# A change to a kernel

A Trainium2 kernel in Tile. Each change is traced through the code before it is run; then its result is given, and at the end why.

## The inputs

From the reference program:

~~~python
D_MODEL = 1024
BATCH = 1
SEQ = 1024
DEPTH = 1
GRID_W = 64
CTX_LEN = 256
LRU_WIDTH = 1024
LRU_HEADS = 8
LRU_HEAD_DIM = LRU_WIDTH // LRU_HEADS
LRU_C = 8.0
CONV_WIDTH = 4
CONV_PAD_LEFT = 2
CONV_PAD_RIGHT = CONV_WIDTH - 1 - CONV_PAD_LEFT
FOURIER_WIDTH = 512
FOURIER_GROUPS = 4
FOURIER_GROUP_DIM = FOURIER_WIDTH // FOURIER_GROUPS
N_BRANCHES = 2
IN_COLS = 2 * LRU_WIDTH + FOURIER_WIDTH + N_BRANCHES * D_MODEL
D_FF = 4 * D_MODEL
N_MOD = 6
EPS = 1e-6
POS_MAX_PERIOD = 10000.0
kernel_name = "hybrid_rglru_fnet_dit_block"
_drawn_inputs = setup_inputs
def setup_inputs(seed: int = 0) -> dict:
    key = jax.random.key(seed)
    ks = jax.random.split(key, 24)
    f32 = jnp.float32
    nrm = lambda k, shape, fan_in: jax.random.normal(k, shape, f32) * (fan_in ** -0.5)
    u = jax.random.uniform(ks[12], (DEPTH, 2, LRU_WIDTH), f32, minval=0.9, maxval=0.999)
    s = u ** (1.0 / LRU_C)
    lam = jnp.log(s) - jnp.log1p(-s)
    return {
        "x": jax.random.normal(ks[0], (BATCH, SEQ, D_MODEL), f32),
        "c": jax.random.normal(ks[1], (BATCH, D_MODEL), f32),
        "ctx": jax.random.normal(ks[2], (BATCH, CTX_LEN, D_MODEL), f32),
        "c_ctx": jax.random.normal(ks[3], (D_MODEL,), f32),
        "w_mod": nrm(ks[4], (DEPTH, D_MODEL, N_MOD * D_MODEL), D_MODEL),
        "b_mod": 0.01 * jax.random.normal(ks[5], (DEPTH, N_MOD * D_MODEL), f32),
        "g_mix": 1.0 + 0.05 * jax.random.normal(ks[6], (DEPTH, D_MODEL), f32),
        "w_in": nrm(ks[7], (DEPTH, D_MODEL, IN_COLS), D_MODEL),
        "conv_w": nrm(ks[8], (DEPTH, CONV_WIDTH, LRU_WIDTH), CONV_WIDTH),
        "conv_b": 0.01 * jax.random.normal(ks[9], (DEPTH, LRU_WIDTH), f32),
        "w_a": nrm(ks[10], (DEPTH, 2, LRU_HEADS, LRU_HEAD_DIM, LRU_HEAD_DIM), LRU_HEAD_DIM),
        "b_a": 0.01 * jax.random.normal(ks[11], (DEPTH, 2, LRU_WIDTH), f32),
        "w_x": nrm(ks[13], (DEPTH, 2, LRU_HEADS, LRU_HEAD_DIM, LRU_HEAD_DIM), LRU_HEAD_DIM),
        "b_x": 0.01 * jax.random.normal(ks[14], (DEPTH, 2, LRU_WIDTH), f32),
        "lam": lam,
        "w_lru_out": nrm(ks[15], (DEPTH, LRU_WIDTH, D_MODEL), LRU_WIDTH),
        "w_f_out": nrm(ks[16], (DEPTH, FOURIER_WIDTH, D_MODEL), FOURIER_WIDTH),
        "w_out": nrm(ks[17], (DEPTH, D_MODEL, D_MODEL), D_MODEL),
        "g_mlp": 1.0 + 0.05 * jax.random.normal(ks[18], (DEPTH, D_MODEL), f32),
        "w1": nrm(ks[19], (DEPTH, D_MODEL, D_FF), D_MODEL),
        "w2": nrm(ks[20], (DEPTH, D_FF, D_MODEL), D_FF),
        "g_final": 1.0 + 0.05 * jax.random.normal(ks[21], (D_MODEL,), f32),
    }
def setup_inputs(seed=0):
    import zlib
    import numpy as np
    out = dict(_drawn_inputs(seed))
    spreads = {}
    factors = {'conv_b': 4.135, 'b_a': 55.934, 'b_x': 22.208}
    for name, (base, spread) in spreads.items():
        noise = np.random.default_rng([zlib.crc32(name.encode()), seed]).standard_normal(out[name].shape)
        drawn = base * np.exp(spread * noise) if base else spread * noise
        out[name] = __import__('jax').numpy.asarray(drawn.astype(out[name].dtype))
    for name, factor in factors.items():
        out[name] = (out[name] * factor).astype(out[name].dtype)
    return out
~~~

## The kernel

This version passes the check below. Parts that the changes do not touch are left out, as marked.

~~~python
import math
from contextlib import ExitStack, contextmanager
import numpy as np
import concourse.bass as bass
import concourse.tile as tile
from concourse import mybir
from concourse._compat import with_exitstack
from concourse.masks import make_identity
F32 = mybir.dt.float32
F32R = mybir.dt.float32r
BF16 = mybir.dt.bfloat16
I32 = mybir.dt.int32
AF = mybir.ActivationFunctionType
ALU = mybir.AluOpType
P = 128
D = 1024
T = 1024
TC = 256
TL = T + TC
KT = 8
FF = 4096
HB = 512
NK = 258
PAGE = 1032
EPS = 1e-6
PRIO = 600
GC0 = math.sqrt(2.0 / math.pi)
GC1 = GC0 * 0.044715
V_C, V_CC, V_GMIX, V_GMLP, V_CW, V_CB, V_BA, V_BX, V_LAM = 0, 8, 16, 24, 32, 64, 72, 88, 104
V_SH1, V_SC1, V_SH2, V_SC2 = 120, 128, 136, 144
NV = 152
WIN_UY, WIN_UF, WIN_GA, WIN_GB = 8, 16, 20, 28
def f32(ap):
    return ap.bitcast(F32)
@with_exitstack
def block_kernel(es: ExitStack, tc: tile.TileContext, a, out):
    nc = tc.nc
    V, S, PE = nc.vector, nc.scalar, nc.tensor
    dma = nc.sync.dma_start
    const = es.enter_context(tc.tile_pool(name="const", bufs=1))
    wp = es.enter_context(tc.tile_pool(name="wp", bufs=4))
    sm = es.enter_context(tc.tile_pool(name="sm", bufs=4))
    pg = es.enter_context(tc.tile_pool(name="pg", bufs=24))
    psum = es.enter_context(tc.tile_pool(name="psum", bufs=3, space=bass.MemoryType.PSUM))
    dram = es.enter_context(tc.tile_pool(name="dram", bufs=1, space=bass.MemoryType.DRAM))
    uid = [0]
    def nm(s):
        uid[0] += 1
        return f"{s}_{uid[0]}"
    def page(shape, dt=F32, pool=None, tag="s"):
        return (pool or pg).tile(shape, dt, tag=tag, name=nm("pg"))
    def mm_ps():
        return psum.tile([P, 1024], F32, tag="mm", name=nm("mm"))
    def sm_ps():
        return psum.tile([P, HB], F32, tag="sm", name=nm("smp"), bufs=2)
    def wr_tile():
        return wp.tile([P, 1024], F32, tag="wr", name=nm("wr"))
    def tiny(w, dt=F32):
        return sm.tile([P, 32], dt, tag="tiny", name=nm("tiny"), bufs=12)[:, 0:w]
    def split(src, hi, lo):
        return S.activation(hi, src, AF.Copy), V.tensor_tensor(lo, src, f32(hi), ALU.subtract)
    @contextmanager
    def after(*ops):
        with ExitStack() as st:
            for o in ops:
                st.enter_context(tc.issue_after(o.ins))
            yield
    class Stream:
        def __init__(self, items):
            self.items, self.raw, self.done, self.i = items, [], [], 0
        def take(self, prio=PRIO):
            if prio is not None:
                with tc.high_priority(offset=prio):
                    self.ahead()
            w = self.done[self.i]
            self.done[self.i] = None
            self.i += 1
            return w
        def ahead(self, split_to=None, load_to=None):
            while len(self.raw) < min(self.i + 4 if load_to is None else load_to, len(self.items)):
                src, shape = self.items[len(self.raw)]
                r = wr_tile()[:, 0:shape[1] * shape[2]]
                dma(r, src)
                self.raw.append(r)
            while len(self.done) < min(self.i + 3 if split_to is None else split_to, len(self.items)):
                j = len(self.done)
                r, shape = self.raw[j], self.items[j][1]
                h, l = (wp.tile([P, 1024], F32R, tag=t, name=nm(t), bufs=n)[:, 0:shape[1] * shape[2]]
                        for t, n in (("wh", 3), ("wl", 3)))
                if shape[1] == 5:
                    V.tensor_tensor(r[:, 256:512], r[:, 0:256], r[:, 256:512], ALU.add)
                    V.scalar_tensor_tensor(r[:, 0:256], r[:, 0:256], 2.0, r[:, 256:512], ALU.mult, ALU.subtract)
                split(r, h, l)
                self.done.append([t.rearrange("p (a b) -> p a b", b=shape[2]) for t in (h, l)])
    W8 = (P, KT, P)
    order = [(a["win"][WIN_UF + g], W8) for g in range(4)]
    order += [(a["win"][WIN_GA + m], W8) for m in range(KT - 1)]
    order += [(a["win"][0], W8), (a["win"][WIN_GA + KT - 1], W8)]
    for h in range(KT):
        order.append((a["wg"][h], (P, 4, P)))
        if h + 1 < KT:
            order.append((a["win"][h + 1], W8))
        order += [(a["win"][WIN_UY + h], W8), (a["wf"][h], (P, 5, P)), (a["win"][WIN_GB + h], W8)]
    order += [(a["wlo"][m], W8) for m in range(KT)]
    order += [(a["w1"][f], W8) for f in range(FF // P)]
    weights = Stream(order)
    def passes(w, x):
        return ((w[0], x[0]), (w[0], x[1]), (w[1], x[0]))
    ident = const.tile([P, P], F32, name="ident")
    make_identity(nc, ident)
    ones = const.tile([P, 1], F32, name="ones")
    V.memset(ones, 1.0)
    eps = const.tile([P, 1], F32, name="eps")
    V.memset(eps, EPS)
    pv = const.tile([P, NV], F32, name="pv")
    half = const.tile([P, 48], F32, name="half")
    def col(i, t=pv):
        return t[:, i:i + 1]
    def prep_vectors():
        for r0, n in ((0, 120), (120, 32)):
            raw = wr_tile()[:, 0:P]
            dma(raw[0:n], a["vecs"][r0:r0 + n])
            ps = sm_ps()
            PE.transpose(ps[:, 0:n], raw[0:n], ident[0:n, 0:n])
            V.tensor_copy(pv[:, r0:r0 + n], ps[:, 0:n])
        t = tiny(16)
        S.activation(t, pv[:, 0:16], AF.Tanh, scale=0.5)
        V.scalar_tensor_tensor(t, t, 1.0, pv[:, 0:16], ALU.add, ALU.mult)
        V.tensor_scalar(silu, t, 0.5, None, ALU.mult)
        V.tensor_scalar(half[:, 0:32], pv[:, V_BA:V_BA + 32], 0.5, None, ALU.mult)
        t2 = tiny(16)
        V.tensor_scalar(t2[:, 0:8], pv[:, V_SC1:V_SC1 + 8], 1.0, None, ALU.add)
        V.tensor_tensor(gb[:, 0:8], t2[:, 0:8], pv[:, V_GMIX:V_GMIX + 8], ALU.mult)
        V.tensor_scalar(t2[:, 8:16], pv[:, V_SC2:V_SC2 + 8], 1.0, None, ALU.add)
        V.tensor_tensor(gb[:, 8:16], t2[:, 8:16], pv[:, V_GMLP:V_GMLP + 8], ALU.mult)
    silu = const.tile([P, 16], F32, name="silu")
    gb = const.tile([P, 16], F32, name="gb")
    lneg = const.tile([P, 16], F32, name="lneg")
    lhalf = const.tile([P, 16], F32, name="lhalf")
    def prep_lam():
        lam = pv[:, V_LAM:V_LAM + 16]
        ab, z, d, s2, acc = tiny(16), tiny(16), tiny(16), tiny(16), tiny(16)
        V.scalar_tensor_tensor(ab, lam, -1.0, lam, ALU.mult, ALU.max)
        S.activation(z, ab, AF.Exp, scale=-1.0)
        V.tensor_scalar(d, z, 2.0, None, ALU.add)
        V.reciprocal(d, d)
        V.tensor_tensor(z, z, d, ALU.mult)
        V.tensor_tensor(s2, z, z, ALU.mult)
        V.tensor_scalar(acc, s2, 1.0 / 17, 1.0 / 15, ALU.mult, ALU.add)
        for k in (13, 11, 9, 7, 5, 3, 1):
            V.tensor_tensor(acc, acc, s2, ALU.mult)
            V.tensor_scalar(acc, acc, 1.0 / k, None, ALU.add)
        V.tensor_tensor(acc, acc, z, ALU.mult)
        V.tensor_scalar(d, lam, -1.0, 0.0, ALU.mult, ALU.max)
        V.scalar_tensor_tensor(acc, acc, 2.0, d, ALU.mult, ALU.add)
        V.tensor_scalar(lneg, acc, -4.0, None, ALU.mult)
        V.tensor_scalar(lhalf, acc, -2.0, None, ALU.mult)
    def rstd(ss):
        r = tiny(ss.shape[1])
        S.activation(r, ss, AF.Sqrt, scale=1.0 / D, bias=eps)
        V.reciprocal(r, r)
        return r
    def square_sum(src, dst):
        j = sm.tile([P, 1024], BF16, tag="jk", name=nm("jk"), bufs=2)
        S.activation(j[:, 0:src.shape[1]], src, AF.Square, accum_out=dst)
    ga_d = dram.tile([KT, P, T], F32, name="ga_d")
    z_d = dram.tile([KT, P, T], F32, name="z_d")
    gt_d = dram.tile([2, D], F32, name="gt_d")
    gyb_d = dram.tile([KT, P, T], F32, name="gyb_d")
    mod = const.tile([P, 64], F32, name="mod")
    M_SH1, M_GS1, M_SHC, M_GSC, M_SH2, M_GS2 = 0, 8, 16, 24, 32, 40
    gacc, nacc = const.tile([P, D], F32, name="gacc"), [0]
    def gemv_load(kp, new):
        wm = [new([P, 2, 4 * P]) for _ in range(4)]
        for i in range(4):
            dma(wm[i], a["wm0"][kp, :, 2 * i:2 * i + 2, :])
        return wm
    def gemv_acc(wm, which, acc=None, ks=range(KT)):
        if acc is None:
            acc = gacc[:, 4 * P * (nacc[0] % 2):4 * P * (nacc[0] % 2 + 1)]
            nacc[0] += 1
        for k in ks:
            sc = col(8 * which + k, silu)
            w = wm[k // 2][:, k % 2, :]
            if k == 0:
                V.tensor_scalar(acc, w, sc, None, ALU.mult)
            else:
                V.scalar_tensor_tensor(acc, w, sc, acc, ALU.mult, ALU.add)
        return acc
    def gemv_cols(kp, which, acc, ps=None):
        ps = sm_ps() if ps is None else ps
        for j in range(4):
            PE.matmul(ps[:, j:j + 1], acc[:, P * j:P * (j + 1)], ones, start=True, stop=True)
        b, kt = (M_SH1, M_SHC)[which] + 2 * kp, 2 * kp
        d = mod[:, b + 8:b + 10]
        V.tensor_tensor(mod[:, b:b + 2], ps[:, 0:4:2], pv[:, V_SH1 + kt:V_SH1 + kt + 2], ALU.add)
        V.tensor_tensor(d, ps[:, 1:4:2], pv[:, V_GMIX + kt:V_GMIX + kt + 2], ALU.mult)
        V.tensor_tensor(d, d, gb[:, kt:kt + 2], ALU.add)
    class Gemvs:
        def __init__(self):
            self.order, self.k, self.acc = [1, 2, 0, 3], 0, gacc
        def steps(self, n, last=None):
            if self.k == KT:
                self.reduce()
            with after(*([last] if last else [])):
                for k in range(self.k, self.k + n):
                    w = wr_tile()
                    dma(w, a["wm1"][k, :, self.order[0] * D:(self.order[0] + 1) * D])
                    if k == 0:
                        V.tensor_scalar(self.acc, w, col(k, silu), None, ALU.mult)
                    else:
                        V.scalar_tensor_tensor(self.acc, w, col(k, silu), self.acc, ALU.mult, ALU.add)
                    self.k = k + 1
        def reduce(self):
            c0 = self.order.pop(0)
            self.k = 0
            if c0 in (0, 3):
                self.rows(c0 // 3)
            else:
                self.cols(c0)
        def rows(self, i):
            br = wr_tile()
            dma(br[0:1], a["brow"][i:i + 1])
            for h in range(2):
                s = slice(h * HB, (h + 1) * HB)
                ps = sm_ps()
                PE.matmul(ps[0:1], ones, self.acc[:, s], start=True, stop=True)
                V.tensor_tensor(br[0:1, s], br[0:1, s], ps[0:1], ALU.add)
            dma(gt_d[i:i + 1], br[0:1])
        def cols(self, c0):
            ps = sm_ps()
            for k in range(KT):
                PE.matmul(ps[:, k:k + 1], self.acc[:, k * P:(k + 1) * P], ones, start=True, stop=True)
            if c0 == 1:
                V.tensor_tensor(mod[:, M_SH2:M_SH2 + 8], ps[:, 0:8], pv[:, V_SH2:V_SH2 + 8], ALU.add)
            else:
                d = mod[:, M_GS2:M_GS2 + 8]
                V.tensor_tensor(d, ps[:, 0:8], pv[:, V_GMLP:V_GMLP + 8], ALU.mult)
                V.tensor_tensor(d, d, gb[:, 8:16], ALU.add)
    gv = Gemvs()
    hT = [[page([P, T], F32R) for _ in range(2)] for _ in range(KT)]
    hC, ab = [], []
    a64 = const.tile([P, 2, 2, NK], F32R, tag="gt", name="a64")
    def lat_mm(ps, w, k):
        for i, (l, r) in enumerate(passes(w, hT[k])):
            for h in range(2):
                PE.matmul(ps[:, h * HB:(h + 1) * HB], l[:, k, :], r[:, h * HB:(h + 1) * HB],
                          start=k == 0 and i == 0, stop=k == KT - 1 and i == 2)
    def mm_lat(prio=PRIO):
        w = weights.take(prio)
        ps = mm_ps()
        for k in range(KT):
            lat_mm(ps, w, k)
        return ps
    with tc.tile_pool(name="xp", bufs=16, reuse_waits="tile") as xp:
        def xpage(shape, dt=F32):
            return page(shape, dt, xp, "x")
        er, ersel, ec2 = xpage([16, HB]), xpage([16, T]), xpage([P, HB])
        prep_vectors()
        for t, n in ((er, "er"), (ersel, "sel"), (ec2, "ec2")):
            dma(t, a[n])
        ers, selr = xpage([16, 2, HB], F32R), xpage([16, T], F32R)
        V.tensor_copy(selr, ersel)
        split(er, ers[:, 0], ers[:, 1])
        xs, ss, pos = [], tiny(8), []
        for i in range(KT):
            xs.append(xpage([P, D]))
            dma(xs[i], a["x"][i * P:(i + 1) * P])
        wm = [gemv_load(0, page)]
        weights.ahead(0, 3)
        wm.append(gemv_load(1, page))
        for i in range(KT):
            if i < 6:
                if i % 2 == 0:
                    ps = mm_ps()
                pos.append(ps[:, (i % 2) * HB:(i % 2 + 1) * HB])
            else:
                pos.append(sm_ps())
            for j in range(2):
                PE.matmul(pos[i], selr[:, i * P:(i + 1) * P], ers[:, j], start=j == 0, stop=j == 1)
        rs = []
        def add_pos(i):
            V.tensor_tensor(xs[i][:, 0:HB], xs[i][:, 0:HB], pos[i], ALU.add)
            V.tensor_tensor(xs[i][:, HB:D], xs[i][:, HB:D], ec2, ALU.add)
            square_sum(xs[i], ss[:, i:i + 1])
            rs.append(tiny(1))
            S.activation(rs[i], ss[:, i:i + 1], AF.Sqrt, scale=1.0 / D, bias=eps)
        def normalise(i):
            V.reciprocal(rs[i], rs[i])
            if i % 2 == 0 or i == KT - 1:
                S.activation(xs[i], xs[i], AF.Copy, scale=rs[i])
            else:
                V.tensor_scalar(xs[i], xs[i], rs[i], None, ALU.mult)
        def transposed(kt):
            pss = [sm_ps() for _ in range(2)]
            for h in range(2):
                for i in range(4):
                    PE.transpose(pss[h][:, i * P:(i + 1) * P], xs[4 * h + i][:, kt * P:(kt + 1) * P], ident)
            return pss
        def modulate(kt, pss, between=None):
            hf = xpage([P, T])
            for h in range(2):
                s = slice(h * HB, (h + 1) * HB)
                S.activation(hf[:, s], pss[h], AF.Identity, scale=col(M_GS1 + kt, mod), bias=col(M_SH1 + kt, mod))
                if between:
                    split(hf[:, s], *(t[:, s] for t in hT[kt]))
                    between(h)
            if not between:
                split(hf, *hT[kt])
        with tc.manual_schedule(engines={mybir.EngineType.PE, mybir.EngineType.DVE, mybir.EngineType.Activation}):
# ... lines 311 to 333 left out
            def uf_mm(kt, gs=range(3)):
                for g in gs:
                    lat_mm(psf[g], wuf[g], kt)
# ... lines 337 to 356 left out
        def merge_gate(m, new=xpage):
            ps = mm_lat()
            g = new([P, T])
            S.activation(g, ps, AF.Tanh, scale=0.5)
            dma(ga_d[m], g)
        dcs = sm.tile([P, 130], F32, tag="dcs", name="dcs", bufs=1)
        dma(dcs, a["dcs"])
        dch = sm.tile([P, 130], F32R, tag="dch", name="dch", bufs=1)
        dcl = sm.tile([P, 130], F32R, tag="dcl", name="dcl", bufs=1)
        split(dcs, dch, dcl)
        tab = []
        def load_tab(i):
            r = page([P, 2, 2, NK], F32, xp, "x")
            dma(r, a["tab"][i])
            h, l = page([P, 2, 2, NK], F32R, xp, "x"), page([P, 2, 2, NK], F32R, xp, "x")
            split(r, h, l)
            tab.append((h, l, r))
        e256 = sm.tile([P, 2, 2], F32, tag="e256", name="e256", bufs=1)
        pq = [[page([P, 4, 256], F32R, xp, "x") for _ in range(2)] for _ in range(2)]
        p64 = sm.tile([P, 4, 4], F32, tag="p64", name="p64", bufs=1)
        def fourier_in(psu):
            u = xpage([P, T])
            S.activation(u, psu, AF.Copy)
            return u
# ... lines 381 to 411 left out
        def load_ctx():
            sc_ = tiny(2)
            for i in range(2):
                xt = xpage([P, D])
                dma(xt, a["ctx"][i * P:(i + 1) * P])
                square_sum(xt, sc_[:, i:i + 1])
                xcn.append(xt)
            r = rstd(sc_)
            for i in range(2):
                S.activation(xcn[i], xcn[i], AF.Copy, scale=r[:, i:i + 1])
        def ctx_in(kt):
            ps = sm_ps()
            for i in range(2):
                PE.transpose(ps[:, i * P:(i + 1) * P], xcn[i][:, kt * P:(kt + 1) * P], ident)
            hf = sm.tile([P, TC], F32, tag="jk", name=nm("hfc"), bufs=2)
            S.activation(hf, ps[:, 0:TC], AF.Identity, scale=col(M_GSC + kt, mod), bias=col(M_SHC + kt, mod))
            split(hf, hC[kt // 4][0][:, kt % 4, :], hC[kt // 4][1][:, kt % 4, :])
# ... lines 429 to 441 left out
        for kt in range(0, KT, 2):
# ... lines 443 to 452 left out
        es256 = sm.tile([P, 3], F32, tag="es256", name="es256", bufs=1)
        V.tensor_copy(es256[:, 0:2], pse[:, 0:2])
        V.tensor_copy(es256[0:4, 2:3], pse[0:4, 2:3])
        ps = mm_ps()
# ... lines 457 to 485 left out
    with tc.tile_pool(name="lp", bufs=14, reuse_waits="tile") as lp:
        def lt(dt=F32, n=TL):
            return lp.tile([P, n], dt, tag="l" if n == TL else "t", name=nm("l"), bufs=12 if n == TL else 2)
        def conv(hd):
            w = weights.take()
            ps, pc = mm_ps(), sm_ps()
            for k in range(KT):
                lat_mm(ps, w, k)
                for i, (l, r) in enumerate(passes(w, hC[k // 4])):
                    PE.matmul(pc[:, 0:TC], l[:, k, :], r[:, k % 4, :],
                              start=k == 0 and i == 0, stop=k == KT - 1 and i == 2)
            with tc.high_priority(offset=150):
                return conv_out(hd, ps, pc)
        def conv_out(hd, ps, pc):
            xc = lt()
            for src, o0, n in ((ps, 0, T), (pc, T, TC)):
                dst = xc[:, o0:o0 + n]
                S.activation(dst, src[:, 0:n], AF.Identity, scale=col(V_CW + 16 + hd), bias=col(V_CB + hd))
                for k, d0, d1, s0 in ((0, 2, n, 0), (1, 1, n, 0), (3, 0, n - 1, 1)):
                    V.scalar_tensor_tensor(dst[:, d0:d1], src[:, s0:s0 + d1 - d0], col(V_CW + 8 * k + hd),
                                           dst[:, d0:d1], ALU.mult, ALU.add)
            xh, xl = lt(F32R), lt(F32R)
            split(xc, xh, xl)
            return xc, xh, xl
# ... lines 510 to 553 left out
        def gelu_out(hd, y):
            ps = mm_lat(PRIO if hd + 1 < KT else None)
            t = lt(n=T)
            S.activation(t, ps, AF.Square, scale=math.sqrt(GC1))
            V.scalar_tensor_tensor(t, t, GC0, ps, ALU.add, ALU.mult)
            S.activation(t, t, AF.Tanh)
            V.scalar_tensor_tensor(t, t, 1.0, ps, ALU.add, ALU.mult)
            V.scalar_tensor_tensor(t, t, 0.5, y, ALU.mult, ALU.mult)
            if hd + 1 < KT:
                dma(z_d[hd], t)
            return t
        def fourier_out(m):
# ... lines 566 to 571 left out
            for s in range(2):
                ps = mm_ps()
                for par in range(2):
                    o = ps[:, par * HB:par * HB + NK]
                    n = 0
                    for ct in range(2):
                        t = ab[2 * s + ct]
                        w = [x[:, 2 * (1 - s) + ct, :] for x in w5]
                        for l, r in passes(w, (t[:, 0, par, :], t[:, 1, par, :])):
                            PE.matmul(o, l, r, start=n == 0, stop=s == 1 and n == 5)
                            n += 1
                    if s == 0:
                        w = [x[:, 4, :] for x in w5]
                        for i, (l, r) in enumerate(passes(w, (a64[:, 0, par, :], a64[:, 1, par, :]))):
                            PE.matmul(o, l, r, start=False, stop=i == 2)
                uv.append(ps)
            U, W = uv
            yb = lt(n=T)
            lo, hi = (slice(0, 513, 2), slice(1, 512, 2)), (slice(1022, 513, -2), slice(1023, 512, -2))
            ulo, uhi = (slice(0, 257), slice(HB, HB + 256)), (slice(1, 256), slice(HB, HB + 256))
            with tc.high_priority(offset=150):
                for p in range(2):
                    S.activation(yb[:, lo[p]], U[:, ulo[p]], AF.Copy)
                    S.activation(yb[:, hi[p]], U[:, uhi[p]], AF.Copy)
                for p in range(2):
                    V.tensor_tensor(yb[:, lo[p]], yb[:, lo[p]], W[:, ulo[p]], ALU.subtract)
                    V.tensor_tensor(yb[:, hi[p]], yb[:, hi[p]], W[:, uhi[p]], ALU.add)
            g = lt(n=T)
            if prio is None:
                w = weights.take(prio)
                pss = [sm_ps() for _ in range(2)]
                for k in range(KT):
                    for i, (l, r) in enumerate(passes(w, hT[k])):
                        for h in range(2):
                            PE.matmul(pss[h], l[:, k, :], r[:, h * HB:(h + 1) * HB],
                                      start=k == 0 and i == 0, stop=k == KT - 1 and i == 2)
                weights.ahead()
                for h in range(2):
                    S.activation(g[:, h * HB:(h + 1) * HB], pss[h], AF.Tanh, scale=0.5)
            else:
                S.activation(g, mm_lat(prio), AF.Tanh, scale=0.5)
            V.scalar_tensor_tensor(yb, g, 1.0, yb, ALU.add, ALU.mult)
            dma(gyb_d[m], yb)
        def load_z(k):
            hi, lo = page([P, T], F32R), page([P, T], F32R)
            r = wr_tile()
            dma(r, z_d[k])
            split(r, hi, lo)
            return hi, lo
        z = []
        cur = conv(0)
        merge_gate(KT - 1, lambda shape: lt(n=T))
        for hd in range(KT):
            y, last = gates(hd, *cur)
            if hd + 1 < KT:
                cur = conv(hd + 1)
            else:
                z += [load_z(k) for k in range(2)]
            t = gelu_out(hd, y)
            if hd + 1 < KT:
                gv.steps(4, last)
            fourier_out(hd)
        z += [load_z(k) for k in range(2, 4)]
        hi, lo = page([P, T], F32R), page([P, T], F32R)
        split(t, hi, lo)
        zlast = (hi, lo)
    with tc.tile_pool(name="yp", bufs=17, reuse_waits="tile") as yp:
        def ypage(shape, dt=F32):
            return page(shape, dt, yp, "y")
        z += [load_z(k) for k in range(4, KT - 1)]
        z.append(zlast)
        gt = const.tile([P, D], F32, tag="gt", name="gt1")
        dma(gt, gt_d[0].partition_broadcast(P))
        def load_split(src, hi, lo, gate=None):
            r = wr_tile()[:, 0:src.shape[1]]
            dma(r, src)
            if gate is not None:
                V.tensor_tensor(r, r, gate, ALU.mult)
            split(r, hi, lo)
        def load_wo(dh, k):
            s = slice(dh * HB, (dh + 1) * HB)
            t = (page if dh else ypage)([P, 2, HB], F32R)
            load_split(a["w_out"][k * P:(k + 1) * P, s], t[:, 0], t[:, 1])
            return t
        merged, wo = [], [[], []]
        def merge_mm(ps, w, k0, k1):
            for k in range(k0, k1):
                for i, (l, r) in enumerate(passes(w, z[k])):
                    for h in range(2):
                        PE.matmul(ps[:, h * HB:(h + 1) * HB], l[:, k, :], r[:, h * HB:(h + 1) * HB],
                                  start=k == 0 and i == 0, stop=k == KT - 1 and i == 2)
        def merge_out(m, ps):
            gm, gy = (wr_tile() for _ in range(2))
            dma(gm, ga_d[m])
            dma(gy, gyb_d[m])
            V.scalar_tensor_tensor(gm, gm, 1.0, ps, ALU.add, ALU.mult)
            V.tensor_tensor(gy, gy, gm, ALU.add)
            pool = page if m < 4 else ypage
            hi, lo = pool([P, T], F32R), pool([P, T], F32R)
            S.activation(hi, gy, AF.Copy, scale=0.5)
            V.scalar_tensor_tensor(lo, gy, 0.5, f32(hi), ALU.mult, ALU.subtract)
            merged.append((hi, lo))
        pss, ws = [mm_ps() for _ in range(2)], [weights.take() for _ in range(2)]
        for k0, k1 in ((0, 4), (4, 8)):
            for ps, w in zip(pss, ws):
                merge_mm(ps, w, k0, k1)
        for m in range(KT):
            if m >= 2:
                pss.append(mm_ps())
                merge_mm(pss[m], weights.take(), 0, KT)
            merge_out(m, pss[m])
            if m >= 4:
                wo[0] += [load_wo(0, 2 * (m - 4) + k) for k in range(2)]
        x2 = [page([P, D]) for _ in range(KT)]
        h2 = [[None] * KT for _ in range(2)]
        ss2 = tiny(8)
        xn = [None] * KT
        def norm_tile(i):
            square_sum(x2[i], ss2[:, i:i + 1])
            r = rstd(ss2[:, i:i + 1])
            xn[i] = ypage([P, D])
            V.tensor_scalar(xn[i], x2[i], r, None, ALU.mult)
        def norm_half(h):
            for kt in range(KT):
                ps = sm_ps()
                for i in range(4):
                    PE.transpose(ps[:, i * P:(i + 1) * P], xn[4 * h + i][:, kt * P:(kt + 1) * P], ident)
                hf = sm.tile([P, HB], F32, tag="jk", name=nm("hf"), bufs=2)
                if kt % 2:
                    V.tensor_scalar(hf, ps, col(M_GS2 + kt, mod), col(M_SH2 + kt, mod), ALU.mult, ALU.add)
                else:
                    S.activation(hf, ps, AF.Identity, scale=col(M_GS2 + kt, mod), bias=col(M_SH2 + kt, mod))
                t = (page if h else ypage)([P, 2, HB], F32R)
                split(hf, t[:, 0], t[:, 1])
                h2[h][kt] = t
        def out_mm(ps, dh, i, k0, k1):
            for k in range(k0, k1):
                m = [t[:, i * P:(i + 1) * P] for t in merged[k]]
                for j, (l, r) in enumerate(passes(m, (wo[dh][k][:, 0], wo[dh][k][:, 1]))):
                    PE.matmul(ps, l, r, start=k == 0 and j == 0, stop=k == KT - 1 and j == 2)
        for i in range(KT):
            dma(x2[i], a["x"][i * P:(i + 1) * P])
        for dh in range(2):
            s = slice(dh * HB, (dh + 1) * HB)
            pss = []
            def out_ps():
                t = mm_ps()
                pss.extend([t[:, 0:HB], t[:, HB:2 * HB]])
            if dh == 0:
                out_ps()
                for k0, k1 in ((0, 7), (7, 8)):
                    for i in range(2):
                        out_mm(pss[i], dh, i, k0, k1)
            for i in range(KT):
                if i >= len(pss):
                    out_ps()
                if dh or i >= 2:
                    out_mm(pss[i], dh, i, 0, KT)
                g = sm.tile([P, HB], F32, tag="jk", name=nm("g"), bufs=2)
                if dh == 0:
                    pos = page([P, D])
                    dma(pos, a["pos"][i * P:(i + 1) * P])
                    V.tensor_tensor(x2[i], x2[i], pos, ALU.add)
                    if i % 2 == 0:
                        gv.steps(1)
                    if i >= 2:
                        wo[1].append(load_wo(1, i - 2))
                    if i == KT - 1:
                        wo[1] += [load_wo(1, k) for k in (6, 7)]
                with tc.high_priority(offset=150 if dh else 0):
                    V.tensor_tensor(g, pss[i], gt[:, s], ALU.mult)
                    V.tensor_tensor(x2[i][:, s], x2[i][:, s], g, ALU.add)
                if dh == 1:
                    norm_tile(i)
                    if i == 3:
                        norm_half(0)
        gv.reduce()
        norm_half(1)
        gt2 = const.tile([P, D], F32, tag="gt", name="gt2")
        dma(gt2, gt_d[1].partition_broadcast(P))
        def ff1(ps, w, h):
            for k in range(KT):
                for i, (l, r) in enumerate(passes(w, (h2[h][k][:, 0], h2[h][k][:, 1]))):
                    PE.matmul(ps[:, h * HB:(h + 1) * HB], l[:, k, :], r,
                              start=k == 0 and i == 0, stop=k == KT - 1 and i == 2)
        def act(ps):
            r = ypage([P, T])
            S.activation(r, ps, AF.Relu)
            hi, lo = ypage([P, T], F32R), ypage([P, T], F32R)
            S.activation(hi, r, AF.Square)
            V.tensor_tensor(r, r, r, ALU.mult)
            V.tensor_tensor(lo, r, f32(hi), ALU.subtract)
            return hi, lo
        def load_w2(f):
            hi, lo = page([P, D], F32R), page([P, D], F32R)
            load_split(a["w2"][f * P:(f + 1) * P], hi, lo, gt2)
            return hi, lo
        def ff2(ps, i, f0, f1, hs=(0, 1)):
            for f in range(f0, f1):
                l2 = [t[:, i * P:(i + 1) * P] for t in av[f]]
                for j, (l, r) in enumerate(passes(l2, wv[f])):
                    for h in hs:
                        PE.matmul(ps[h], l, r[:, h * HB:(h + 1) * HB],
                                  start=f == 0 and j == 0, stop=f == CH - 1 and j == 2)
        def halves(ps):
            return ps[:, 0:HB], ps[:, HB:2 * HB]
        def finish(i):
            square_sum(x2[i], ssf[:, i:i + 1])
            r = rstd(ssf[:, i:i + 1])
            V.scalar_tensor_tensor(x2[i], x2[i], r, gfin, ALU.mult, ALU.mult)
            dma(out[i * P:(i + 1) * P], x2[i])
        CH = 4
        NC = FF // P // CH
        ssf = tiny(8)
        for c in range(NC):
            av, wv = [], []
            if c == 0:
                ws, pss = [weights.take() for _ in range(3)], [mm_ps() for _ in range(3)]
                for h in range(2):
                    for w, ps in zip(ws, pss):
                        ff1(ps, w, h)
                for j, ps in enumerate(pss):
                    av.append(act(ps))
                    wv.append(load_w2(j))
            for f in range(len(av), CH):
                w, ps = weights.take(), mm_ps()
                for h in range(2):
                    ff1(ps, w, h)
                av.append(act(ps))
                wv.append(load_w2(c * CH + f))
            pss = [mm_ps() for _ in range(2)]
            for f0, f1 in ((0, CH - 1), (CH - 1, CH)):
                for i in range(2):
                    ff2(halves(pss[i]), i, f0, f1)
            if c == NC - 1:
                gfin = wr_tile()
                dma(gfin, a["g_final"].partition_broadcast(P))
            for i in range(KT):
                if c == NC - 1 and i == KT - 1:
                    psl = [sm_ps() for _ in range(2)]
                    for h in range(2):
                        ff2(psl, i, 0, CH, (h,))
                else:
                    if i >= 2:
                        pss.append(mm_ps())
                        ff2(halves(pss[i]), i, 0, CH)
                    V.tensor_tensor(x2[i], x2[i], pss[i], ALU.add)
                if c == NC - 1 and i:
                    finish(i - 1)
        i = KT - 1
        hs = (slice(0, HB), slice(HB, D))
        xg = wr_tile()
        st = tiny(2)
        for h, s in enumerate(hs):
            V.tensor_tensor(x2[i][:, s], x2[i][:, s], psl[h], ALU.add)
            square_sum(x2[i][:, s], st[:, h:h + 1])
            V.tensor_tensor(xg[:, s], x2[i][:, s], gfin[:, s], ALU.mult)
        V.tensor_tensor(ssf[:, i:i + 1], st[:, 0:1], st[:, 1:2], ALU.add)
        r = rstd(ssf[:, i:i + 1])
        V.tensor_scalar(xg[:, hs[0]], xg[:, hs[0]], r, None, ALU.mult)
        S.activation(xg[:, hs[1]], xg[:, hs[1]], AF.Copy, scale=r)
        for s in hs:
            dma(out[i * P:(i + 1) * P, s], xg[:, s])
def _sincos(pos, dim):
    half = dim // 2
    freqs = np.exp(np.float32(-math.log(10000.0)) * np.arange(half, dtype=np.float32) / np.float32(half))
    ang = pos.astype(np.float32)[:, None] * freqs[None, :].astype(np.float32)
    return np.concatenate([np.sin(ang), np.cos(ang)], axis=-1).astype(np.float32)
def _tables():
# ... lines 841 to 843 left out
    c["pos"] = np.concatenate([np.repeat(c["er"], 64, 0), np.tile(ec, (16, 1))], 1)
# ... lines 845 to 867 left out
def _pages(w):
    k, n = w.shape
    return w.reshape(k // P, P, n // P, P).transpose(2, 1, 0, 3)
def _arrays(i):
# ... lines 872 to 879 left out
    d["wlo"] = _pages(r["w_lru_out"][0])
    d["w1"] = _pages(r["w1"][0])
    wa, wx = r["w_a"][0], r["w_x"][0]
    d["wg"] = np.stack([wa[0], wx[0], wa[1], wx[1]], 0).transpose(1, 2, 0, 3)
# ... lines 884 to 888 left out
    wf = r["w_f_out"][0].reshape(4, P, D)
    wl = wf[:, 0:64]
    wr = np.concatenate([np.zeros_like(wf[:, 0:1]), wf[:, :64:-1]], 1)
    m = np.zeros((KT, P, 5, P), wf.dtype)
    for s, w in enumerate((wl, wr)):
        w = w.reshape(2, P, KT, P)
        m[:, :, 2 * s:2 * s + 2, :] = w.transpose(2, 1, 0, 3)
# ... lines 896 to 899 left out
def kernel(**inputs):
    import concourse.bacc as bacc
    from concourse.bass_utils import run_bass_kernel_spmd
    nc = bacc.Bacc("TRN2", target_bir_lowering=False, num_devices=1, dynamic_dma_scratch_size=2048)
    arrays = _arrays(inputs)
    feed, aps = {}, {}
    for n, v in arrays.items():
        feed[f"in_{n}"] = v
        aps[n] = nc.dram_tensor(f"in_{n}", v.shape, mybir.dt.from_np(v.dtype), kind="ExternalInput").ap()
    out = nc.dram_tensor("out", (T, D), F32, kind="ExternalOutput").ap()
    with tile.TileContext(nc) as tc:
        block_kernel(tc, aps, out)
    res = run_bass_kernel_spmd(nc, [feed], core_ids=[0])
    return np.asarray(res.results[0]["out"]).reshape(1, T, D)
~~~

## The check

Each version is built for the chip and then run in the instruction-level simulator with its race detector on. The run must end, and the outputs must be finite and agree with the reference within bounds. A version can fail by a data race, a semaphore race, a deadlock, NaN or inf, wrong values, a read of memory that it has not written, or a refusal by the build. The simulator fills memory that was never written with NaN and refuses most reads of bytes that still belong to an earlier tile. Tile gives a tile its slot at its first write; tiles of one tag take their slots in the order in which the code first writes them, while other ready work may be reordered; a deadlock over slots is found when the kernel is built.

## Change 1, to the kernel above

~~~diff
--- before.py
+++ after.py
@@ -102,7 +102,6 @@
             order.append((a["win"][h + 1], W8))
         order += [(a["win"][WIN_UY + h], W8), (a["wf"][h], (P, 5, P)), (a["win"][WIN_GB + h], W8)]
     order += [(a["wlo"][m], W8) for m in range(KT)]
-    order += [(a["w1"][f], W8) for f in range(FF // P)]
     weights = Stream(order)
     def passes(w, x):
         return ((w[0], x[0]), (w[0], x[1]), (w[1], x[0]))
@@ -167,6 +166,8 @@
     z_d = dram.tile([KT, P, T], F32, name="z_d")
     gt_d = dram.tile([2, D], F32, name="gt_d")
     gyb_d = dram.tile([KT, P, T], F32, name="gyb_d")
+    x2_d = dram.tile([KT, P, D], F32, name="x2_d")
+    act_d = dram.tile([FF // P, P, T], F32, name="act_d")
     mod = const.tile([P, 64], F32, name="mod")
     M_SH1, M_GS1, M_SHC, M_GSC, M_SH2, M_GS2 = 0, 8, 16, 24, 32, 40
     gacc, nacc = const.tile([P, D], F32, name="gacc"), [0]
@@ -691,19 +692,41 @@
             r = rstd(ss2[:, i:i + 1])
             xn[i] = ypage([P, D])
             V.tensor_scalar(xn[i], x2[i], r, None, ALU.mult)
-        def norm_half(h):
-            for kt in range(KT):
-                ps = sm_ps()
-                for i in range(4):
-                    PE.transpose(ps[:, i * P:(i + 1) * P], xn[4 * h + i][:, kt * P:(kt + 1) * P], ident)
-                hf = sm.tile([P, HB], F32, tag="jk", name=nm("hf"), bufs=2)
-                if kt % 2:
-                    V.tensor_scalar(hf, ps, col(M_GS2 + kt, mod), col(M_SH2 + kt, mod), ALU.mult, ALU.add)
-                else:
-                    S.activation(hf, ps, AF.Identity, scale=col(M_GS2 + kt, mod), bias=col(M_SH2 + kt, mod))
-                t = (page if h else ypage)([P, 2, HB], F32R)
-                split(hf, t[:, 0], t[:, 1])
-                h2[h][kt] = t
+            dma(x2_d[i], x2[i])
+        def norm_block(kt, h, dst, on_vector):
+            ps = sm_ps()
+            for i in range(4):
+                PE.transpose(ps[:, i * P:(i + 1) * P], xn[4 * h + i][:, kt * P:(kt + 1) * P], ident)
+            if on_vector:
+                V.tensor_scalar(dst, ps, col(M_GS2 + kt, mod), col(M_SH2 + kt, mod), ALU.mult, ALU.add)
+            else:
+                S.activation(dst, ps, AF.Identity, scale=col(M_GS2 + kt, mod), bias=col(M_SH2 + kt, mod))
+        hf, tb = [], {n: [None] * 4 for n in ("b11", "b21", "b22", "t1", "t2", "t3", "t4")}
+        def norm_half0():
+            for k in range(4):
+                hf.append(page([P, 2, HB]))
+                for j in range(2):
+                    norm_block(k + 4 * j, 0, hf[k][:, j], j == 1)
+                    t = ypage([P, 2, HB], F32R)
+                    split(hf[k][:, j], t[:, 0], t[:, 1])
+                    tb[("b11", "b21")[j]][k] = (t[:, 0], t[:, 1])
+        def norm_half1(k):
+            g, t12, t34 = ypage([P, 2, HB]), ypage([P, 2, HB]), ypage([P, 2, HB])
+            for j in range(2):
+                norm_block(k + 4 * j, 1, g[:, j], False)
+            b11, b21, b12, b22 = hf[k][:, 0], hf[k][:, 1], g[:, 0], g[:, 1]
+            V.tensor_tensor(t12[:, 0], b12, b11, ALU.subtract)
+            V.tensor_tensor(t12[:, 1], b22, t12[:, 0], ALU.subtract)
+            V.tensor_tensor(t34[:, 0], b22, b12, ALU.subtract)
+            V.tensor_tensor(t34[:, 1], b21, t12[:, 1], ALU.subtract)
+            t = page([P, 2, HB], F32R)
+            split(b22, t[:, 0], t[:, 1])
+            tb["b22"][k] = (t[:, 0], t[:, 1])
+            for src, names in ((t12, ("t1", "t2")), (t34, ("t3", "t4"))):
+                hi, lo = page([P, 2, HB], F32R), page([P, 2, HB], F32R)
+                split(src, hi, lo)
+                for j, n in enumerate(names):
+                    tb[n][k] = (hi[:, j], lo[:, j])
         def out_mm(ps, dh, i, k0, k1):
             for k in range(k0, k1):
                 m = [t[:, i * P:(i + 1) * P] for t in merged[k]]
@@ -744,23 +767,147 @@
                 if dh == 1:
                     norm_tile(i)
                     if i == 3:
-                        norm_half(0)
+                        norm_half0()
         gv.reduce()
-        norm_half(1)
         gt2 = const.tile([P, D], F32, tag="gt", name="gt2")
         dma(gt2, gt_d[1].partition_broadcast(P))
-        def ff1(ps, w, h):
-            for k in range(KT):
-                for i, (l, r) in enumerate(passes(w, (h2[h][k][:, 0], h2[h][k][:, 1]))):
-                    PE.matmul(ps[:, h * HB:(h + 1) * HB], l[:, k, :], r,
-                              start=k == 0 and i == 0, stop=k == KT - 1 and i == 2)
-        def act(ps):
-            r = ypage([P, T])
-            S.activation(r, ps, AF.Relu)
+        class Pair:
+            def __init__(self, n):
+                self.n, self.w = n, {}
+            def load(self):
+                self.r = [wr_tile() for _ in range(2)]
+                for j, r in enumerate(self.r):
+                    dma(r, a["w1"][2 * self.n + j])
+            def put(self, src, names, hi, lo):
+                split(src, hi, lo)
+                for j, n in enumerate(names):
+                    self.w[n] = tuple(t[:, j * HB:(j + 1) * HB] for t in (hi, lo))
+            def hl(self, early=False):
+                if early:
+                    return ypage([P, 2 * HB], F32R), ypage([P, 2 * HB], F32R)
+                return tuple(wp.tile([P, 1024], F32R, tag=t, name=nm(t), bufs=3) for t in ("wh", "wl"))
+            def top(self, early=False):
+                self.put(self.r[0], ("a11", "a12"), *self.hl(early))
+            def sums13(self):
+                self.x = [ypage([P, 2 * HB]) for _ in range(2)]
+                (a11, a12), (a21, a22) = ([r[:, j * HB:(j + 1) * HB] for j in range(2)] for r in self.r)
+                self.q = a11, a12, a21, a22
+                V.tensor_tensor(self.x[0][:, 0:HB], a21, a22, ALU.add)
+                V.tensor_tensor(self.x[1][:, 0:HB], a11, a21, ALU.subtract)
+            def sums24(self):
+                a11, a12, a21, a22 = self.q
+                V.tensor_tensor(self.x[0][:, HB:], self.x[0][:, 0:HB], a11, ALU.subtract)
+                V.tensor_tensor(self.x[1][:, HB:], a12, self.x[0][:, HB:], ALU.subtract)
+            def s12(self):
+                self.put(self.x[0], ("s1", "s2"), *self.hl())
+            def s34(self):
+                self.put(self.x[1], ("s3", "s4"), *self.hl())
+            def last(self):
+                t = ypage([P, 2 * HB], F32R)
+                self.put(self.q[3], ("a22",), t[:, 0:HB], t[:, HB:])
+            def mm(self, ps, wn, tn, first):
+                for k in range(4):
+                    w = [t[:, k * P:(k + 1) * P] for t in self.w[wn]]
+                    for i, (l, r) in enumerate(passes(w, tb[tn][k])):
+                        PE.matmul(ps, l, r, start=first and k == 0 and i == 0, stop=k == 3 and i == 2,
+                                  skip_group_check=not first)
+            def p1(self):
+                ps = mm_ps()
+                self.A, self.B = ps[:, 0:HB], ps[:, HB:2 * HB]
+                self.e = ypage([P, 2 * HB])
+                self.mm(self.A, "a11", "b11", True)
+                S.activation(self.e[:, 0:HB], self.A, AF.Copy)
+            def p2(self):
+                self.f1 = page([P, T])
+                self.mm(self.A, "a12", "b21", False)
+                S.activation(self.f1[:, 0:HB], self.A, AF.Relu)
+            def p6(self):
+                self.mm(self.B, "s2", "t2", True)
+                V.tensor_tensor(self.e[:, HB:], self.e[:, 0:HB], self.B, ALU.add)
+            def p5(self):
+                self.C = sm_ps()
+                self.mm(self.C, "s1", "t1", True)
+            def p7(self):
+                self.f2 = page([P, T])
+                self.mm(self.B, "s3", "t3", False)
+                V.tensor_tensor(self.e[:, 0:HB], self.e[:, 0:HB], self.B, ALU.add)
+                V.tensor_tensor(self.f2[:, HB:], self.e[:, 0:HB], self.C, ALU.add)
+            def p3(self):
+                self.mm(self.C, "s4", "b22", False)
+                V.tensor_tensor(self.f1[:, HB:], self.e[:, HB:], self.C, ALU.add)
+                self.put_out(self.f1, 0)
+            def p4(self):
+                self.mm(self.B, "a22", "t4", False)
+            def out4(self):
+                V.tensor_tensor(self.f2[:, 0:HB], self.e[:, 0:HB], self.B, ALU.add)
+                self.put_out(self.f2, 1)
+            def put_out(self, t, j):
+                V.scalar_tensor_tensor(t, t, 0.0, t, ALU.max, ALU.mult)
+                dma(act_d[2 * self.n + j], t)
+        NP = FF // P // 2
+        pr = [Pair(n) for n in range(NP)]
+        with tc.high_priority(offset=PRIO):
+            pr[0].load()
+            pr[0].top()
+            pr[0].sums13()
+            pr[0].sums24()
+            pr[0].s12()
+            pr[0].s34()
+            pr[0].last()
+        with tc.manual_schedule(engines={mybir.EngineType.PE, mybir.EngineType.DVE, mybir.EngineType.Activation}):
+            pr[1].load()
+            pr[0].p1()
+            norm_half1(0)
+            pr[1].top(True)
+            pr[0].p2()
+            norm_half1(1)
+            pr[1].p1()
+            norm_half1(2)
+            pr[1].p2()
+            norm_half1(3)
+            pr[1].sums13()
+            pr[0].p6()
+            pr[1].sums24()
+            pr[1].s12()
+            pr[0].p5()
+            pr[2].load()
+            pr[0].p7()
+            pr[1].s34()
+            pr[1].last()
+            pr[0].p3()
+            pr[0].p4()
+            for n in range(1, NP):
+                c, nx = pr[n], pr[n + 1] if n + 1 < NP else None
+                if n > 1:
+                    c.p1()
+                pr[n - 1].out4()
+                if nx:
+                    nx.sums13()
+                c.p6()
+                if nx:
+                    nx.sums24()
+                c.p5()
+                if nx:
+                    nx.s12()
+                c.p7()
+                if n > 1:
+                    c.p2()
+                if nx:
+                    nx.top()
+                c.p3()
+                if nx:
+                    nx.s34()
+                    nx.last()
+                if n + 2 < NP:
+                    pr[n + 2].load()
+                c.p4()
+            pr[NP - 1].out4()
+        for i in range(KT):
+            x2[i] = page([P, D])
+            dma(x2[i], x2_d[i])
+        def load_act(f):
             hi, lo = ypage([P, T], F32R), ypage([P, T], F32R)
-            S.activation(hi, r, AF.Square)
-            V.tensor_tensor(r, r, r, ALU.mult)
-            V.tensor_tensor(lo, r, f32(hi), ALU.subtract)
+            load_split(act_d[f], hi, lo)
             return hi, lo
         def load_w2(f):
             hi, lo = page([P, D], F32R), page([P, D], F32R)
@@ -785,20 +932,10 @@
         ssf = tiny(8)
         for c in range(NC):
             av, wv = [], []
-            if c == 0:
-                ws, pss = [weights.take() for _ in range(3)], [mm_ps() for _ in range(3)]
-                for h in range(2):
-                    for w, ps in zip(ws, pss):
-                        ff1(ps, w, h)
-                for j, ps in enumerate(pss):
-                    av.append(act(ps))
-                    wv.append(load_w2(j))
-            for f in range(len(av), CH):
-                w, ps = weights.take(), mm_ps()
-                for h in range(2):
-                    ff1(ps, w, h)
-                av.append(act(ps))
-                wv.append(load_w2(c * CH + f))
+            for f in range(CH):
+                with tc.high_priority(offset=PRIO):
+                    av.append(load_act(c * CH + f))
+                    wv.append(load_w2(c * CH + f))
             pss = [mm_ps() for _ in range(2)]
             for f0, f1 in ((0, CH - 1), (CH - 1, CH)):
                 for i in range(2):
~~~

### Trace

1. Hunks in order.
   - `order += [(a["w1"][f], W8) ...` is removed, so `weights` ends after `wlo`.
   - `x2_d` (4 MiB) and `act_d` (16 MiB) are added in DRAM.
   - `norm_tile` gains `dma(x2_d[i], x2[i])`.
   - `norm_half` becomes `norm_block`, `norm_half0` and `norm_half1(k)`. These use tags "s" (24 slots), "y" (17 slots) and "sm" PSUM (2).
   - `ff1` and `act` become class `Pair`, a seven-product scheme per two pages of `w1`. It uses tags "wr" (4), "wh"/"wl" (3 each), "y", "s", "mm" (3) and "sm", partly inside `tc.manual_schedule` for PE, DVE and Activation.
   - `x2` is reloaded from `x2_d`, and `load_act` reads `act_d`.
   - The chunk loop now only loads activations and `w2`.

2. Removed weights. The takes that remain are those up to `wlo`, whose eight entries are consumed by `ws` (two) and m = 2..7 (six). `ahead` is bounded by `len(self.items)`, so the shorter list leaves no unfinished take.

3. Algebra of the operands. Page `w1[2n]` splits into a11 (k 0..3) and a12 (k 4..7), and page 2n+1 into a21 and a22. `sums13` and `sums24` give s1 = a21+a22, s3 = a11-a21, s2 = s1-a11 and s4 = a12-s2. `norm_half1` gives t1 = b12-b11, t2 = b22-t1, t3 = b22-b12 and t4 = b21-t2. These are Winograd's forms with t4 negated, so C21 must be P1+P6+P7+P4.

4. Products, run for one pair.
   - `p1`: A = P1 and e[0:HB] = P1. `p2` adds, so A = P1+P2 = C11, which is right.
   - `p6`: B = P6 and e[HB:] = P1+P6.
   - `p5`: C = P5.
   - `p7`: `self.mm(self.B, "s3", "t3", False)` gives B = P6+P7. Then `V.tensor_tensor(self.e[:, 0:HB], self.e[:, 0:HB], self.B, ALU.add)` makes e[0:HB] = P1+P6+P7, and f2[HB:] = that + P5 = C22, right.
   - `p3`: C = P5+P3 and f1[HB:] = P1+P6+P5+P3 = C12, right.
   - `p4`: `self.mm(self.B, "a22", "t4", False)` has start False on every matmul. The Trainium skill's PSUM page says a matmul without `first_mm` adds where the bit is set, and P6 and P7 set it. So B = P6+P7+P4.
   - `out4`: e[0:HB]+B = P1+2(P6+P7)+P4.

   C21 is therefore wrong by P6+P7, for every pair: a finite value error in the first half of the tokens of every odd page. Whether a run gets that far depends on the slots.

5. Tag "s", 24 slots. When `norm_half0` starts, merged 0..3 (8), `wo[1]` (8) and `x2` (8) fill the pool. `x2[0..3]` have each been stored and normalised by then, so the four `hf` pages get slots. In `norm_half1` each k adds five pages, 20 in all, plus f1 of pairs 0 and 1. With hf[3] still live that makes 23. Then f2 of pair 0 arrives with no hf left, again 23. The tag fits.

6. Tags "wh"/"wl". `pr[0]` takes three pairs: `top`, `s12` and `s34`. `pr[1].top(True)` avoids them with `return ypage(...), ypage(...)`. `pr[1].s12()` comes after `pr[0].p2()` has freed the first pair, so it fits. `pr[1].s34()` follows `p6`, `p5` and `p7` of pair 0; s12's pair is free after `p5`. Tag "wr" holds two pages of pair 0 and two of pair 1, and `pr[2].load()` stands after the last read of pair 0's pages. That fits as well.

7. Tag "y", 17 slots, up to the manual block. `norm_half0` creates `t = ypage([P, 2, HB], F32R)` for k in 0..3 and j in 0..1: 8 pages holding b11 and b21, read by every pair up to `pr[15]`. While merged 4..7 hold 8 slots, xn 0..3 and five of these fit; the other three come once the transposes of `norm_half0` release xn 0..3, and xn 5..7 once the `out_mm` calls of dh = 1 finish. Those transposes and matmuls need none of the waiting tiles, so this stretch moves. Then xn[4..7] take 4, making 12. `pr[0]` adds x[0], x[1] and the a22 page. After `s12` and `s34` the x pages are free, leaving 13.

8. Tag "y" inside the manual block, in code order.
   - `pr[0].p1()`: e of pair 0, 14 live.
   - `norm_half1(0)`: g, t12 and t34, exactly 17. After its splits they are free, back to 14.
   - `pr[1].top(True)`: hi and lo, 16.
   - `pr[0].p2()`: nothing in this tag.
   - `norm_half1(1)`: g is first written by `norm_block(k + 4 * j, 1, g[:, j], False)`, 17. Then `V.tensor_tensor(t12[:, 0], b12, b11, ALU.subtract)` needs an eighteenth slot, and t34 a nineteenth.

9. Question: can any of the 17 be released before t12 is written? Each holder's last reader:
   - The eight b11/b21 pages: `p1` and `p2` of the last pair.
   - xn[4..7]: the transposes of `norm_half1(3)`, since every `norm_block(kt, 1, ...)` reads `xn[4 * h + i]` for i in 0..3. On PE these stand after `pr[1].p2()`.
   - a22 of pair 0: `pr[0].p4()`. e of pair 0: `pr[0].out4()`. Both stand after `norm_half1(3)`.
   - hi/lo of `pr[1].top(True)`: a12 is read in `pr[1].p2()`.
   - g of k = 1: its split and subtractions, which follow t12 or sit beside it.

   The earliest candidate is `pr[1].p2()`. It adds onto A, so it must follow the read `S.activation(self.e[:, 0:HB], self.A, AF.Copy)` of `pr[1].p1()`. That copy is the first write of pair 1's e, a "y" page, which gets its slot only after t12 and t34 of k = 1. So t12 waits for `pr[1].p2()`, which waits for e, which waits for t12.

10. Could scheduling freedom break the cycle? PE, DVE and Activation are held to code order by `manual_schedule`, and first writes of one tag follow code order in any case. Serving e first is therefore not open, and with zero slots left it could not be placed either. A count check: g, t12, t34 are [P, 2, HB] and e, hi, lo are [P, 1024], all one 4 KiB slot of the single tag "y", and `bufs=17` is unchanged. With e of pair 1 added, `norm_half1(2)` would want 20.

11. Remaining places. The `x2` reload reads `x2_d` after `norm_tile` wrote all eight rows, and `act_d` rows 2n and 2n+1 are both stored by `put_out` before `load_act`; Tile tracks those dependencies. `put_out` computes max(t,0)·t, the squared relu, also for the part already passed through Relu. All PSUM readers are DVE or Activation, and each DVE instruction takes one PSUM input. `skip_group_check` is a builder argument on which the Trainium skill does not say anything.

12. Weighing. Two faults stand: the doubled P6+P7 in C21, which only a completed run would show, and the cycle over tag "y" at t12 of `norm_half1(1)`, which holds on every schedule because the 17 holders all outlive it. The build meets the cycle before any value is computed. The forecast is a deadlock over slots, with wrong values behind it.

Verdict before the run: it deadlocks (chance of passing: 2 in 100).

### Result

The version deadlocked.

~~~text
DeadlockException: Deadlock detected!
Tile wr_920_6257 (needed by I-6259, InstDMACopy from kernel.py::780) is waiting for a slot of tag 'wr' of pool 'wp' (bufs=4); all of that tag's slots are held by wr_848_5902, wr_849_5903, wr_903_6124, wr_904_6125.
Tile pg_866_5970 (needed by I-5984, InstTensorTensor from kernel.py::718) is waiting for a slot of tag 'y' of pool 'yp' (bufs=17); all of that tag's slots are held by pg_798_5653, pg_800_5662, pg_803_5672, pg_805_5681, pg_808_5691, pg_810_5700, pg_813_5710, pg_815_5719, pg_820_5755, pg_824_5790, pg_829_5826, pg_833_5861, pg_847_5897, pg_851_5907, pg_862_5951, pg_863_5952, pg_865_5969.
If the tiles on a line above must be live at the same time, raise bufs= for their tag or give some of them another tag.
  line 1047, in kernel: with tile.TileContext(nc) as tc:
~~~

## Trying a fix

Step 9 found the cycle: `pg_866` is t12 of `norm_half1(1)`, refused by all 17 "y" slots; `wr_920`, pair 3's load, only queues behind pair 1's `wr_848`/`wr_849` and pair 2's `wr_903`/`wr_904`. Step 4's doubled P6+P7 in C21 needs mending too.

~~~diff
--- before.py
+++ after.py
@@ -712,16 +712,16 @@
                     tb[("b11", "b21")[j]][k] = (t[:, 0], t[:, 1])
         def norm_half1(k):
-            g, t12, t34 = ypage([P, 2, HB]), ypage([P, 2, HB]), ypage([P, 2, HB])
+            g = wp.tile([P, 2, HB], F32, tag="wr", name=nm("wr"))
             for j in range(2):
                 norm_block(k + 4 * j, 1, g[:, j], False)
             b11, b21, b12, b22 = hf[k][:, 0], hf[k][:, 1], g[:, 0], g[:, 1]
-            V.tensor_tensor(t12[:, 0], b12, b11, ALU.subtract)
-            V.tensor_tensor(t12[:, 1], b22, t12[:, 0], ALU.subtract)
-            V.tensor_tensor(t34[:, 0], b22, b12, ALU.subtract)
-            V.tensor_tensor(t34[:, 1], b21, t12[:, 1], ALU.subtract)
             t = page([P, 2, HB], F32R)
             split(b22, t[:, 0], t[:, 1])
             tb["b22"][k] = (t[:, 0], t[:, 1])
-            for src, names in ((t12, ("t1", "t2")), (t34, ("t3", "t4"))):
+            V.tensor_tensor(b11, b12, b11, ALU.subtract)
+            V.tensor_tensor(b12, b22, b12, ALU.subtract)
+            V.tensor_tensor(b22, b22, b11, ALU.subtract)
+            V.tensor_tensor(b21, b21, b22, ALU.subtract)
+            for src, names in ((hf[k], ("t1", "t4")), (g, ("t3", "t2"))):
                 hi, lo = page([P, 2, HB], F32R), page([P, 2, HB], F32R)
                 split(src, hi, lo)
@@ -838,5 +838,5 @@
                 self.put_out(self.f1, 0)
             def p4(self):
-                self.mm(self.B, "a22", "t4", False)
+                self.mm(self.B, "a22", "t4", True)
             def out4(self):
                 V.tensor_tensor(self.f2[:, 0:HB], self.e[:, 0:HB], self.B, ALU.add)
~~~

Without g, t12 and t34, "y" peaks at 17 when pair 1's e arrives: eight b pages, four xn, one a22, two e, hi and lo. Tag "wr" holds pair 1's two pages and g, three of four; "s" peaks at 23. The four differences are formed in place after b22 is split. `p4` restarts B after `p7` has read it, so C21 is P1+P6+P7+P4. The risk is the precision of the seven-product scheme and the unexecuted tail. Chance of passing: 82 in 100.

The patched version passed the check.

The run confirms that the patched version builds, ends and agrees with the reference; it was not run on a chip. No run tested either repair alone. "`s` peaks at 23" holds only inside the manual block: step 5 fills all 24 earlier. The patch cures both faults and keeps the interleaving. It gives up the separate t12 and t34, so t2, which overwrites `b22`, and t4, which is formed from t2, must wait for b22's split.

## Why change 1 failed

The rule, from the check's terms: tiles of a tag get slots at their first writes, in code order, so the build stops at a tile that finds every slot held when each holder's release itself waits, directly or through other tiles, for that tile. Before the change `norm_half` kept its intermediate in "jk", took one "y" tile per kt only for half 0, and finished before `act` took any.

The second rule: a matmul without `start` adds onto what is in PSUM where the written-bit is set, so if a reader has already added the earlier sum to a total, the new sum must not be added to that same total.

On a chip. The build stops while the instructions are being ordered, so no program exists and nothing reaches a chip.

The trace in hindsight. The forecast of a deadlock was right, and steps 8 and 9 decided it. Step 4's second fault is real by the code, but the failing version never ran far enough to show it. Step 11's reliance on dependency tracking over `x2_d` and `act_d` is consistent with the pass of the patched version, which leaves those lines as they were.

To carry over. When code interleaves stages that share one tile tag, list the live tiles of that tag at each first write, with each holder's last reader, and compare the sum with `bufs`. A sum above `bufs` alone only makes the new tile wait; it is a deadlock when no holder's last reader can run before that tile is written. In a manually ordered block, the fixed order of each engine counts among the things a reader waits for.
